# A change to a kernel

A Trainium2 kernel in Tile. Each change is traced through the code before it is run; then its result is given, and at the end why.

## The inputs

From the reference program:

~~~python
D_MODEL = 1024
BATCH = 1
SEQ = 512
DEPTH = 2
GRID_W = 64
CTX_LEN = 256
RMS_EPS = 1e-6
N_MOD = 6
RWKV_HEADS = 8
RWKV_HEAD_DIM = 64
RWKV_DIM = RWKV_HEADS * RWKV_HEAD_DIM
RWKV_DECAY_LORA = 64
RWKV_ICLR_LORA = 64
RWKV_GATE_LORA = 160
RWKV_LNX_EPS = 64e-5
GDN_HEADS = 4
GDN_HEAD_DIM = 128
GDN_DIM = GDN_HEADS * GDN_HEAD_DIM
GDN_CONV_W = 5
GDN_CHUNK = 64
ATTN_Q_HEADS = 8
ATTN_KV_HEADS = 2
ATTN_GROUP = ATTN_Q_HEADS // ATTN_KV_HEADS
ATTN_HEAD_DIM = 64
ATTN_Q_DIM = ATTN_Q_HEADS * ATTN_HEAD_DIM
ATTN_KV_DIM = ATTN_KV_HEADS * ATTN_HEAD_DIM
ATTN_BLOCK = 128
ROPE_THETA = 10000.0
N_BRANCH = 3
FFN_HIDDEN = -(-8 * D_MODEL // (3 * 256)) * 256
IN_SIZES = (3 * RWKV_DIM, 3 * GDN_DIM, GDN_DIM, ATTN_Q_DIM, 2 * ATTN_KV_DIM)
IN_DIM = 3 * RWKV_DIM + 4 * GDN_DIM + ATTN_Q_DIM + 2 * ATTN_KV_DIM
IN_SPLIT_POINTS = (3 * RWKV_DIM, 3 * RWKV_DIM + 3 * GDN_DIM, 3 * RWKV_DIM + 4 * GDN_DIM, 3 * RWKV_DIM + 4 * GDN_DIM + ATTN_Q_DIM)
~~~

The reference program's inputs, by name, type and shape:

~~~text
x: float32 [1, 512, 1024]
c: float32 [1, 1024]
ctx: float32 [1, 256, 1024]
c_ctx: float32 [1024]
ada_w: float32 [2, 1024, 6144]
ada_b: float32 [2, 6144]
norm1: float32 [2, 1024]
norm2: float32 [2, 1024]
w_in: float32 [2, 1024, 4352]
rwkv_mu_x: float32 [2, 3, 1024]
rwkv_mu_rkv: float32 [2, 3, 512]
rwkv_w0: float32 [2, 2, 512]
rwkv_w1: float32 [2, 2, 1024, 64]
rwkv_w2: float32 [2, 2, 64, 512]
rwkv_a0: float32 [2, 2, 512]
rwkv_a1: float32 [2, 2, 1024, 64]
rwkv_a2: float32 [2, 2, 64, 512]
rwkv_g1: float32 [2, 1024, 160]
rwkv_g2: float32 [2, 160, 512]
rwkv_k_k: float32 [2, 512]
rwkv_k_a: float32 [2, 512]
rwkv_r_k: float32 [2, 8, 64]
rwkv_lnx_w: float32 [2, 512]
rwkv_lnx_b: float32 [2, 512]
gdn_conv: float32 [2, 1536, 5]
gdn_w_alpha: float32 [2, 2, 1024, 4]
gdn_dt_bias: float32 [2, 2, 4]
gdn_A_log: float32 [2, 2, 4]
gdn_w_beta: float32 [2, 2, 1024, 4]
gdn_norm: float32 [2, 128]
attn_q_norm: float32 [2, 64]
attn_k_norm: float32 [2, 64]
w_up_a: float32 [2, 512, 1024]
w_up_b: float32 [2, 512, 1024]
w_up_c: float32 [2, 512, 1024]
w_gate: float32 [2, 1024, 3072]
b_gate: float32 [2, 3072]
w_out: float32 [2, 1024, 1024]
ffn_w1: float32 [2, 1024, 2816]
ffn_w3: float32 [2, 1024, 2816]
ffn_w2: float32 [2, 2816, 1024]
final_norm: float32 [1024]
~~~

## The kernel

This version passes the check below. Parts that the changes do not touch are left out, as marked.

~~~python
import math
import numpy as np
import concourse.bass as bass
import concourse.tile as tile
from concourse import mybir
F32 = mybir.dt.float32
F32R = mybir.dt.float32r
AF = mybir.ActivationFunctionType
ALU = mybir.AluOpType
AX = mybir.AxisListType
D = 1024
KT = 8
DEPTH = 2
TC, TL = 256, 512
# ... lines 15 to 24 left out
PV = {}
# ... lines 26 to 49 left out
NCO = _c
# ... lines 51 to 53 left out
def constants():
# ... lines 55 to 79 left out
    row, col = tt // GRID_W, tt % GRID_W
# ... lines 81 to 96 left out
    cb = np.zeros((128, 5))
# ... lines 98 to 104 left out
def tiles_of(w):
    L, K, M = w.shape
    return w.reshape(L, K // 128, 128, M // 128, 128).transpose(0, 3, 2, 1, 4)
def layout(i):
# ... lines 109 to 117 left out
    for nm, key in (("win", "w_in"), ("wg", "w_gate"), ("wa", "w_up_a"), ("wb", "w_up_b"), ("wc", "w_up_c"),
                    ("wo", "w_out"), ("f1", "ffn_w1"), ("f3", "ffn_w3"), ("f2", "ffn_w2")):
# ... lines 120 to 142 left out
    for nm in ("k_k", "k_a", "r_k", "lnx_w", "lnx_b"):
# ... lines 144 to 151 left out
    for nm in ("dt_bias", "A_log"):
        b, _ = PV[nm]
# ... lines 154 to 159 left out
class Prog:
# ... lines 161 to 167 left out
    def pv(self, name, i=0):
        o, _ = PV[name]
        return self.P[:, o + i:o + i + 1]
    def co(self, name, lo=0, hi=None):
        o, w = CO[name]
        return self.C[:, o + lo:o + (w if hi is None else hi)]
# ... lines 174 to 180 left out
    def load_w(self, src, kt=KT):
# ... lines 182 to 184 left out
    def mm3(self, ps, wh, wl, xh, xl, first=True, last=True):
        nc = self.nc
        nc.tensor.matmul(ps, wh, xh, start=first, stop=False)
        nc.tensor.matmul(ps, wh, xl, start=False, stop=False)
        nc.tensor.matmul(ps, wl, xh, start=False, stop=last)
    def psd(self, seg):
        n = TL if seg == "L" else TC
        return self.pp.tile([128, n], F32, name="d" + seg, tag="d" + seg, bufs=2 if seg == "L" else 1)
# ... lines 193 to 200 left out
    def build(self):
        nc, tc, A = self.nc, self.tc, self.A
        pool = lambda name, bufs=1, **k: tc.tile_pool(name=name, bufs=bufs, **k)
        with pool("cst") as cst, pool("wp", 2) as wp, pool("pp", 2, space=bass.MemoryType.PSUM) as pp, \
                pool("dr", space=bass.MemoryType.DRAM) as dr, pool("hp") as hp, pool("sb", 2) as sb:
            self.cst, self.wp, self.pp, self.dr, self.hp, self.sb = cst, wp, pp, dr, hp, sb
            C = cst.tile([128, NCO], F32, name="C")
# ... lines 208 to 237 left out
    def ada(self, l, n, pool, tag, bufs=2):
        nc, A = self.nc, self.A
        ps = self.pp.tile([128, 512], F32, name="adaps", tag=tag, bufs=2)
# ... lines 241 to 249 left out
        nc.scalar.copy(sb, ps)
        mp = self.pp.tile([128, 4, 2], F32, name="adamp", tag=tag, bufs=2)
        for m in range(4):
            nc.tensor.matmul(mp[:, m, :], sb[:, 128 * m:128 * m + 128], self.co("sel2"), start=True, stop=True)
        ob, _ = PV["ada_b"]
        b = self.Ps[l][:, ob + 4 * n:ob + 4 * n + 4].unsqueeze(2).to_broadcast([128, 4, 2])
        nc.vector.tensor_tensor(self.MODs[l][:, 4 * n:4 * n + 4, :], mp, b, ALU.add)
    def scale_vec(self, l, name, which, normname):
        nc = self.nc
        g = self.cst.tile([128, 8, 2], F32, name=f"{name}{l}")
        o, _ = PV[normname]
        nb = self.Ps[l][:, o:o + 8].unsqueeze(2).to_broadcast([128, 8, 2])
        nc.vector.scalar_tensor_tensor(g, self.MODs[l][:, 8 * which:8 * which + 8, :], 1.0, nb, ALU.add, ALU.mult)
        return g
    def rstd_from(self, dst, ps, scale, eps, post=None):
        nc = self.nc
        nc.scalar.activation(dst, ps, AF.Ln, bias=eps, scale=scale)
        nc.scalar.activation(dst, dst, AF.Exp, scale=-0.5, bias=post if post is not None else 0.0)
    def norm(self, x, n, gain, shift, hi, lo, pool, col):
        nc = self.nc
        seg = "L" if n == TL else "C"
        ps = self.psd(seg)
        for k in range(KT):
            sq = pool.tile([128, n], F32, name="sq", tag="nt" + seg)
            nc.scalar.activation(sq, x(k), AF.Square)
            nc.tensor.matmul(ps, self.co("ones"), sq, start=(k == 0), stop=(k == KT - 1))
        rs = pool.tile([128, n], F32, name="rs", tag="nr" + seg, bufs=1)
        self.rstd_from(rs, ps, 1.0 / D, self.co("cb", 0, 1))
        for k in range(KT):
            t = pool.tile([128, n], F32, name="nt", tag="nt" + seg)
            nc.vector.tensor_tensor(t, x(k), rs, ALU.mult)
            nc.vector.tensor_scalar(t, t, gain[:, k, col:col + 1], shift[:, k, col:col + 1], ALU.mult, ALU.add)
            nc.scalar.copy(hi[:, k, :], t)
            nc.gpsimd.tensor_tensor(lo[:, k, :], t, hi[:, k, :].bitcast(F32), ALU.subtract)
    def htiles(self, what):
        return {s: (self.hp.tile([128, KT, n], F32R, name=what + "h", tag="hh" + s),
                    self.hp.tile([128, KT, n], F32R, name=what + "l", tag="hl" + s)) for s, n in (("L", TL), ("C", TC))}
    def norm1(self, l, x, pool):
        G1 = self.scale_vec(l, "G1", 1, "norm1")
        self.h = self.htiles("h")
        for s, n, col in (("C", TC, 1), ("L", TL, 0)):
            xt = x[s]
            self.norm(lambda k: xt[:, k, :], n, G1, self.MODs[l][:, 0:8, :], self.h[s][0], self.h[s][1], pool, col)
    def layer(self):
        nc, tc, l = self.nc, self.tc, self.l
        self.segs = ["L"] if self.last else ["L", "C"]
        self.S12 = ["C", "L"]
        self.yd = {b: self.dr.tile([128, 4, T], F32, name=f"y{b}{l}") for b in "abc"}
        self.gd = self.dr.tile([128, 4, T], F32, name=f"g{l}")
        self.zd = self.dr.tile([128, 4, T], F32, name=f"z{l}")
        self.td = self.dr.tile([128, 24, T], F32, name=f"t{l}")
        self.hbg = self.sb.tile([128, 24], F32, name="hb", tag="hb")
        o, _ = PV["b_gate"]
# ... lines 303 to 307 left out
        with pool("sx") as self.sx:
            with pool("sl") as self.sc:
                self.lora_g()
                self.gdn_scalars()
            with pool("sa") as self.sc:
                self.attention()
            if self.stop("attn"):
                return
# ... lines 316 to 321 stand in the diff
                    u()
                for p in range(2):
                    self.units = (g_tiles(1) if p == 0 else []) + z_tiles(p)
                    if p == 1:
                        self.units += gates[:6]
                        del gates[:6]
                    self.g_begin(p)
                    n = -(-len(self.units) // 6)
                    for grp in (("C", 0), ("L", 0), ("L", 1)):
# ... lines 331 to 337 left out
        with pool("sr") as self.sc:
            self.R = {j: {} for j in range(4)}
# ... lines 340 to 343 left out
            for j in range(4):
# ... lines 345 to 350 left out
                for grp in (("C", 0), ("L", 0), ("L", 1)):
# ... lines 352 to 359 left out
    def zt(self, nm, n=TL):
        return self.sb.tile([128, TL], F32, name=nm, tag="z", bufs=4)[:, :n]
    def page(self, seg, name, tag="p", bufs=1):
        n = TL if seg == "L" else TC
        return self.sc.tile([128, n], F32, name=name, tag=tag + seg, bufs=bufs)
# ... lines 365 to 370 left out
    def gate(self, m):
# ... lines 372 to 374 left out
        for s in self.segs:
            n = TL if s == "L" else TC
            t = self.zt("tg", n)
            nc.scalar.activation(t, pg[s], AF.Tanh, bias=self.hbg[:, m:m + 1], scale=0.5)
            t0 = TC if s == "L" else 0
            nc.sync.dma_start(self.td[:, m, t0:t0 + n], t)
    def shifted(self, ps, n, width, scale, rows=128, prow=0):
# ... lines 382 to 385 left out
        nc.scalar.activation(up[:rows, width:width + n], ps[prow:prow + rows], AF.Copy, scale=scale)
        return up
    def lora(self, c0, w, mi):
        nc, sc = self.nc, self.sc
        mo, _ = PV["mu_x"]
        wt = self.wp.tile([128, 8, 128], F32, name="l1w", tag="wst")
        nc.sync.dma_start(wt[:, :, 0:w], self.A["l1"][self.l][:, :, c0:c0 + w])
        wm = self.wp.tile([128, 8, 128], F32, name="l1m", tag="wst")
        nw = 128 if w == 128 else 32
        mub = self.P[:, mo + 8 * mi:mo + 8 * mi + 8].unsqueeze(2).to_broadcast([128, 8, nw])
        if w == 128:
            nc.vector.tensor_tensor(wm, wt, mub, ALU.mult)
            nc.vector.tensor_tensor(wt, wt, wm, ALU.subtract)
            return wt, wm
        nc.vector.tensor_tensor(wm[:, :, 32:64], wt[:, :, 0:32], mub, ALU.mult)
        nc.vector.tensor_tensor(wm[:, :, 0:32], wt[:, :, 0:32], wm[:, :, 32:64], ALU.subtract)
        nc.vector.tensor_copy(wm[:, :, 64:128], wt[:, :, 32:96])
        return wm
    def mixed(self, s, psq, up, rows=128):
# ... lines 405 to 408 left out
        return z
    def lora_dense(self, wq, wm, segs):
        wh, wl = self.split(wm[:])
        ps = self.dense(wh, wl, self.h, segs)
        up = {s: self.shifted(ps[s], TL if s == "L" else TC, 1, 0.5) for s in segs}
        wh, wl = self.split(wq[:])
# ... lines 415 to 421 stand in the diff
        for s in self.S12:
            n = TL if s == "L" else TC
            self.gdn_rows(s, n, ps[s])
            if s not in self.segs:
                continue
            z = self.mixed(s, ps, self.shifted(ps[s], n, 1, 0.5, 32, 32), 32)
            nc.scalar.activation(z[0:32], z[0:32], AF.Tanh, scale=0.5)
            nc.vector.tensor_scalar(z[0:32], z[0:32], 0.5, 0.5, ALU.mult, ALU.add)
            g = sc.tile([128, n], F32R, name="ghx" + s, bufs=1)
            nc.scalar.copy(g[0:32], z[0:32])
            nc.vector.tensor_tensor(g[32:64], z[0:32], g[0:32].bitcast(F32), ALU.subtract)
            nc.scalar.copy(g[64:96], z[0:32])
            gh["x", s] = g
        wq, wm = self.lora(256, 128, 2)
        psq, up = self.lora_dense(wq, wm, self.segs)
        for s in self.segs:
            n = TL if s == "L" else TC
            z = self.mixed(s, psq, up[s])
            nc.scalar.activation(z, z, AF.Tanh, scale=0.5)
# ... lines 441 to 443 left out
            nc.scalar.copy(g, z)
            nc.gpsimd.tensor_tensor(gl, z, g[:].bitcast(F32), ALU.subtract)
            gh["g", s] = (g, gl)
        for j in range(4):
            g2 = self.g2_weights(j)
            for s in self.segs:
                n = TL if s == "L" else TC
                ps = self.psd(s)
                self.mm3(ps, g2[0], g2[1], *gh["g", s], True, False)
                nc.tensor.matmul(ps, g2[2], gh["x", s][0:96], start=False, stop=True)
                z = self.zt("gj", n)
                nc.scalar.copy(z, ps)
                t0 = TC if s == "L" else 0
                nc.sync.dma_start(self.gd[:, j, t0:t0 + n], z)
    def lora_wa(self):
        nc, l, sc = self.nc, self.l, self.sc
        self.hid = {}
        for i, what in enumerate("wa"):
# ... lines 462 to 474 left out
        o, _ = PV["w0"]
        nc.vector.tensor_scalar(self.hb2, self.P[:, o:o + 16], 0.5, None, ALU.mult)
    def r_tile(self, j, ti):
        nc, A, l = self.nc, self.A, self.l
        mo, _ = PV["mu_rkv"]
        nm = "rkv"[ti]
        segs = self.segs if nm == "r" else self.S12
        wh, wl = self.load_w(A["win"][l, 4 * ti + j])
        ps = self.dense(wh, wl, self.h, segs)
# ... lines 484 to 487 left out
        for s in segs:
# ... lines 489 to 492 left out
            t = self.page(s, nm, bufs=7)
# ... lines 494 to 509 left out
    def r_begin(self, j):
        nc, A, l, sc, R = self.nc, self.A, self.l, self.sc, self.R[j]
# ... lines 512 to 514 left out
        self.S = sc.tile([128, 2, 64], F32, name="S", tag="S", bufs=3)
# ... lines 516 to 522 left out
    def inverse(self, MT):
        nc, sc, pp = self.nc, self.sc, self.pp
# ... lines 525 to 531 left out
        L, X = i1("Lm", 272), i1("X", 272)
# ... lines 533 to 554 left out
        for o in range(2):
            W = sc.tile([128, 16, 2, 16], F32, name="W", tag="i2", bufs=6)
            src = sq(X).rearrange("p i j -> p j i") if o == 0 else sq(X)
# ... lines 558 to 576 left out
        TT = sc.tile([128, 8, 64], F32, name="TT", tag="TT", bufs=2)
        nc.vector.tensor_tensor(TT, mm(Y2, XB2), XB2, ALU.add)
        return TT
    def r_group(self, j, seg, g):
        nc, l, sc, pp = self.nc, self.l, self.sc, self.pp
        outs = seg in self.segs
        final = seg == "L" and g == 1
        base = (lambda d: 0) if seg == "C" else (lambda d: 256 * (g if d == 0 else 1 - g))
        K = {nm: self.R[j].get((nm, seg)) for nm in ("r", "k", "v", "kk", "o", "ks")}
        rows = lambda h: slice(64 * h, 64 * h + 64)
# ... lines 587 to 589 left out
        e2 = lambda nm: sc.tile([128, 2, 256], F32, name=nm, tag="e2", bufs=4)
        cs, aa = e2("cs"), e2("aa")
        for d in range(2):
            ps = pp.tile([128, 2, 256], F32, name="lps", tag="sp", bufs=2)
            for i, nm in enumerate("wa"):
                hid = self.hid[nm, seg][rows(d), base(d):base(d) + 256]
                nc.tensor.matmul(ps[:, i, :], self.wa2[rows(d), i, :], hid, start=True, stop=True)
            for i, dst in enumerate((cs, aa)):
                src = ps[:, i, :] if d == 0 else ps[:, i, ::-1]
                nc.scalar.activation(dst[:, d, :], src, AF.Tanh, bias=self.hb2[:, 8 * i + 4 * d + j:8 * i + 4 * d + j + 1], scale=0.5)
# ... lines 600 to 604 left out
        c4 = lambda ap: ap.rearrange("p (c t) -> p c t", t=64)
        nc.scalar.activation(EC[:, :, :, 1:65], cs[:].rearrange("p d (c t) -> p d c t", t=64), AF.Exp, scale=-KAPPA)
        EL = sc.tile([128, 2, 4], F32, name="EL", tag="EL", bufs=2)
        nc.gpsimd.tensor_copy(EL, EC[:, :, :, 64])
        Ei = e2("Ei")
        nc.scalar.activation(Ei, cs, AF.Exp, scale=KAPPA)
        kd = e2("kd")
        nc.vector.tensor_scalar(kd, aa, self.ka2[:, 0:1], self.ka2[:, 1:2], ALU.mult, ALU.add)
        AR = sc.tile([128, 2, 4, 2, 64], F32, name="AR", tag="AR", bufs=2)
        BK = sc.tile([128, 2, 9, 64], F32, name="BK", tag="BK", bufs=1)
        for d in range(2):
            nc.vector.tensor_tensor(kd[:, d, :], kd[:, d, :], sl(K["k"], d), ALU.mult)
            nc.vector.scalar_tensor_tensor(aa[:, d, :], aa[:, d, :], 1.0, sl(K["kk"], d), ALU.add, ALU.mult)
            nc.vector.tensor_tensor(AR[:, d, :, 0, :], c4(sl(K["kk"], d)), EC[:, d, :, 0:64], ALU.mult)
            if outs:
                nc.vector.tensor_tensor(AR[:, d, :, 1, :], c4(sl(K["r"], d)), EC[:, d, :, 1:65], ALU.mult)
                ks = sl(K["ks"], d)
                if (seg == "C" and d == 0) or (seg == "L" and g == 0):
# ... lines 623 to 631 left out
        MT = sc.tile([128, 4, 2, 64], F32, name="MT", tag="MT", bufs=1)
        LK = sc.tile([128, 4, 2, 64], F32, name="LK", tag="LK", bufs=2)
        INC = sc.tile([128, 2, 4, 2, 64], F32, name="INC", tag="INC", bufs=2)
        na = 2 if outs else 1
        bc = lambda nm, r: self.co(nm)[r].unsqueeze(1).to_broadcast([r.stop - r.start, 4, 64])
        for s2 in range(0, 4, 2):
            for h in range(2):
                ps = pp.tile([128, 4, 128], F32, name="aps", tag="sp", bufs=2)
                for st in (s2, s2 + 1):
                    for d in range(2):
                        nc.tensor.matmul(ps[:, 2 * (st - s2) + d, 0:64 * na], bk(h, d, st),
                                         AR[rows(h), d, st, 0:na].rearrange("p a t -> p (a t)"), start=True, stop=True)
                m = lambda ap: ap.rearrange("p a b t -> p (a b) t")
                nc.vector.tensor_tensor(m(MT[rows(1 - h), s2:s2 + 2]), ps[rows(1 - h), :, 0:64], bc("mS", rows(1 - h)), ALU.mult)
                nc.vector.tensor_tensor(m(LK[rows(h), s2:s2 + 2]), ps[rows(h), :, 0:64], bc("mS", rows(h)), ALU.mult)
                if outs:
                    nc.vector.tensor_tensor(m(INC[:, h, s2:s2 + 2]), ps[:, :, 64:128], bc("mI", slice(0, 128)), ALU.mult)
        BT = sc.tile([128, 2, 8, 64], F32, name="BT", tag="BT", bufs=2)
        for h in range(2):
            ps = pp.tile([128, 8, 64], F32, name="tps", tag="sp", bufs=2)
            for c in range(8):
                nc.tensor.transpose(ps[:, c, :], bk(h, c // 4, c % 4), self.co("ident")[rows(h), rows(h)])
            nc.scalar.copy(BT[:, h], ps)
        UV = sc.tile([128, 4, 2, 2, 64], F32, name="UV", tag="UV", bufs=2)
        vr = sc.tile([128, 256], F32, name="vr", tag="vr", bufs=1)
        nc.gpsimd.tensor_copy(vr, sl(K["v"], 1))
        for d in range(2):
            ps = pp.tile([128, 4, 128], F32, name="tpv", tag="sp", bufs=2)
            src = sl(K["v"], 0) if d == 0 else vr
            for c in range(4):
                nc.tensor.transpose(ps[0:64, c, :], src[:, 64 * c:64 * c + 64], self.co("ident"))
            for h in range(2):
                nc.scalar.copy(UV[rows(h), :, d, h, :], ps[0:64, :, rows(h)])
        TT = self.inverse(MT[:].rearrange("p s d t -> p (s d) t"))
        for st in range(4):
            S = self.S
# ... lines 668 to 676 stand in the diff
            for d in range(2):
                for h in range(2):
                    r = rows(1 - h)
                    nc.tensor.matmul(U[r, d, :], TT[r, 2 * st + d, :], Xs[r, d, :], start=True, stop=True)
            nc.scalar.copy(UV[rows(1), st, :, 0, :], U[rows(1)])
            nc.vector.tensor_copy(UV[rows(0), st, :, 1, :], U[rows(0)])
            if not (final and st == 3):
                SP = pp.tile([128, 2, 64], F32, name="SP", tag="ch")
                for d in range(2):
                    for h in range(2):
                        nc.tensor.matmul(SP[rows(h), d, :], BT[:, h, 4 * d + st, :], UV[:, st, d, h, :], start=True, stop=True)
                S2 = sc.tile([128, 2, 64], F32, name="S", tag="S", bufs=3)
                nc.vector.tensor_tensor(S2, SP, S, ALU.add)
                for d in range(2):
                    nc.vector.tensor_scalar(S2[:, d, :], S2[:, d, :], EL[:, d, st:st + 1], None, ALU.mult)
                self.S = S2
            if outs:
# ... lines 694 to 702 stand in the diff
                    if first:
                        nc.scalar.copy(dst, O[:, d, :])
                    else:
                        nc.vector.tensor_tensor(dst, O[:, d, :], dst, ALU.add)
    def r_out(self, j):
        nc, l, sc, A = self.nc, self.l, self.sc, self.A
        brk = sc.tile([128, 128], F32, name="brk", tag="brk", bufs=1)
        nc.vector.tensor_scalar(brk, self.co("bo"), self.pv("r_k", j), None, ALU.mult)
        for s in self.segs:
            n = TL if s == "L" else TC
            o = self.R[j]["o", s]
            self.dump(f"o{j}{s}{l}", o)
            t0 = TC if s == "L" else 0
            ps = self.psd(s)
            nc.tensor.matmul(ps, self.co("bo64"), o, start=True, stop=True)
            nc.vector.tensor_tensor(o, o, ps, ALU.subtract)
            sq = self.zt("osq", n)
            nc.scalar.activation(sq, o, AF.Square)
            ps2 = self.psd(s)
            nc.tensor.matmul(ps2, self.co("bo64"), sq, start=True, stop=True)
            rs = self.zt("ors", n)
            self.rstd_from(rs, ps2, 1.0, self.co("cb", 1, 2))
            nc.vector.tensor_tensor(o, o, rs, ALU.mult)
            nc.vector.tensor_scalar(o, o, self.pv("lnx_w", j), self.pv("lnx_b", j), ALU.mult, ALU.add)
            ks = self.R[j]["ks", s]
            nc.gpsimd.tensor_tensor(ks, ks, self.R[j]["r", s], ALU.mult)
            ps3 = self.psd(s)
            nc.tensor.matmul(ps3, brk, ks, start=True, stop=True)
            bv = self.zt("bv", n)
            nc.vector.tensor_tensor(bv, ps3, self.R[j]["v", s], ALU.mult)
            nc.gpsimd.tensor_tensor(o, o, bv, ALU.add)
            nc.sync.dma_start(self.yd["a"][:, j, t0:t0 + n], o)
    def g2_weights(self, j):
# ... lines 736 to 740 left out
        lo = self.sc.tile([128, 128], F32R, name="g2l", tag="g2l", bufs=2)
        nc.scalar.copy(h[:, 0, :], wa[:, 0, :])
        nc.gpsimd.tensor_tensor(lo, wa[:, 0, :], h[:, 0, :].bitcast(F32), ALU.subtract)
        nc.scalar.copy(h[0:32, 1, :], wa[0:32, 1, :])
        nc.scalar.copy(h[32:64, 1, :], wa[0:32, 1, :])
        nc.vector.tensor_tensor(h[64:96, 1, :], wa[0:32, 1, :], h[0:32, 1, :].bitcast(F32), ALU.subtract)
        return h[:, 0, :], lo, h[0:96, 1, :]
# ... lines 748 to 754 stand in the diff
        y = self.zt("gy")
        nc.scalar.activation(y[r, :n], ps[r], AF.Identity, bias=self.pv("dt_bias")[r])
        e = self.zt("ge")
        nc.scalar.activation(e[r, :n], y[r, :n], AF.Abs)
        nc.scalar.activation(e[r, :n], e[r, :n], AF.Exp, scale=-1.0)
        nc.scalar.activation(e[r, :n], e[r, :n], AF.Ln, bias=self.co("cb", 3, 4)[r])
        nc.vector.scalar_tensor_tensor(e[r, :n], y[r, :n], 0.0, e[r, :n], ALU.max, ALU.add)
        ea = self.sb.tile([128, 1], F32, name="ea", tag="ea")
# ... lines 763 to 771 stand in the diff
        def select(out, h, typ, mov):
            for d in range(2):
# ... lines 774 to 782 stand in the diff
                    for d in range(2):
                        nc.tensor.matmul(ps[64 * d:64 * d + 64, c0 + c, i, :], R[r, 64 * c:64 * c + 64],
                                         self.co("x16")[r, 8 * d:8 * d + 8], start=True, stop=True)
            nc.vector.tensor_copy(GL[r, c0:c0 + nch], self.GC[s][r, 63::64])
        small = lambda nm: self.sx.tile([128, 12, 4], F32, name=nm, bufs=1)
        self.gcT, self.btT, self.eg, self.nbe, self.ekl = (small(x) for x in ("gcT", "btT", "eg", "nbe", "ekl"))
        nc.vector.tensor_copy(self.gcT, ps[:, :, 0, 0:4])
        nc.vector.tensor_copy(self.btT, ps[:, :, 1, 4:8])
        self.bth = small("bth")
        nc.vector.tensor_scalar(self.bth, self.btT, 0.5, None, ALU.mult)
        nc.scalar.activation(self.eg, self.gcT, AF.Exp)
        nc.vector.scalar_tensor_tensor(self.nbe, self.eg, -1.0, self.btT, ALU.mult, ALU.mult)
        ps2 = pp.tile([128, 12, 12], F32, name="glp", tag="sp", bufs=2)
        for h in range(4):
            select(ps2[:, h, :], h, 0, GL[r])
            for d in range(2):
                one = self.co("ident")[r, 64 + 32 * d + h:65 + 32 * d + h].to_broadcast([40, 128])
                nc.tensor.matmul(ps2[:, 4 + 2 * h + d, :], one, GL[r], start=True, stop=True)
        nc.vector.tensor_tensor(self.ekl, ps2[:, 0:4, :].rearrange("p h s -> p s h"), self.gcT, ALU.subtract)
        nc.scalar.activation(self.ekl, self.ekl, AF.Exp)
        self.egl = self.sx.tile([128, 8, 12], F32, name="egl", bufs=1)
        nc.scalar.activation(self.egl, ps2[:, 4:12, :], AF.Exp)
    def g_tile(self, p, hh, typ):
        nc, A, l, sc, G = self.nc, self.A, self.l, self.sc, self.G[p]
# ... lines 807 to 812 stand in the diff
                G["kq", hh, s] = sc.tile([128, n // 64, 2, 64], F32, name="KQ", tag="KQ" + s, bufs=4 if s == "L" else 3)
        segs = self.S12 if nm in "kv" else self.segs
        wh, wl = self.load_w(A["win"][l, 12 + 4 * typ + h])
        ps = self.dense(wh, wl, self.h, segs)
        for s in segs:
            n = TL if s == "L" else TC
            up = self.shifted(ps[s], n, 2, 1.0)
            tap = lambda i: self.P[:, co + (4 * typ + h) * 5 + i:co + (4 * typ + h) * 5 + i + 1]
            a = self.zt("ca", n)
            nc.vector.tensor_scalar(a, up[:, 0:n], tap(0), None, ALU.mult)
            for i in range(1, 5):
                nc.vector.scalar_tensor_tensor(a, up[:, i:i + n], tap(i), a, ALU.mult, ALU.add)
            t = self.zt("ct", n)
            nc.scalar.activation(t, a, AF.Tanh, scale=0.5)
            if nm == "v":
# ... lines 828 to 840 stand in the diff
        pz = self.dense(wh, wl, self.h, self.segs)
        for s in self.segs:
            n = TL if s == "L" else TC
            t = self.zt("gz", n)
            nc.scalar.activation(t, pz[s], AF.Tanh, scale=0.5)
            nc.vector.scalar_tensor_tensor(t, t, 1.0, pz[s], ALU.add, ALU.mult)
            t0 = TC if s == "L" else 0
            nc.sync.dma_start(self.zd[:, h, t0:t0 + n], t)
    def g_begin(self, p):
        sc = self.sc
        for s in self.segs:
            self.G[p]["o", s] = sc.tile([128, 2, TL if s == "L" else TC], F32, name="go", tag="go" + s, bufs=1)
        self.S = sc.tile([128, 2, 2, 128], F32, name="GS", tag="GS", bufs=2)
        self.nc.gpsimd.memset(self.S, 0.0)
    def g_group(self, p, seg, g):
        nc, l, sc, pp = self.nc, self.l, self.sc, self.pp
        outs = seg in self.segs
        final = seg == "L" and g == 1
        s0 = 0 if seg == "C" else 4 + 4 * g
# ... lines 860 to 924 stand in the diff
                                               VB[:, hh, st, :], ALU.mult, ALU.add)
            U = pp.tile([128, 2, 128], F32, name="GU", tag="ch")
            for hh in range(2):
                for d in range(2):
                    r = rows(d)
                    nc.tensor.matmul(U[r, hh, :], TT[r, 4 * hh + st, :], X[r, hh, :], start=True, stop=True)
            Us = sc.tile([128, 2, 128], F32, name="GUs", tag="GX", bufs=4)
# ... lines 932 to 963 stand in the diff
                    if d == 1:
# ... lines 965 to 973 stand in the diff
        nc.vector.tensor_scalar(gn, self.pv("gdn_norm"), 0.5, None, ALU.mult)
        for hh in range(2):
            for s in self.segs:
                n = TL if s == "L" else TC
                o = self.G[p]["o", s][:, hh, :]
                sq = self.zt("yq", n)
                nc.scalar.activation(sq, o, AF.Square)
                ps = self.psd(s)
                nc.tensor.matmul(ps, self.co("ones"), sq, start=True, stop=True)
                self.rstd_from(sq, ps, 1.0 / 128, self.co("cb", 0, 1))
# ... lines 984 to 987 left out
    def attention(self):
        nc, A, l, pp = self.nc, self.A, self.l, self.pp
        sa = self.sc
        if True:
# ... lines 992 to 994 left out
            for i, nm in enumerate(("cos", "sin")):
                o, w = CO[nm]
                nc.sync.dma_start(rope[:, i, :], A["co"][:, o:o + w])
            rows = lambda h: slice(64 * h, 64 * h + 64)
            def normed(ps, s, gain, dst):
                n = TL if s == "L" else TC
                zt = lambda nm: self.zt(nm, n)
                sq = zt("aq")
                nc.scalar.copy(dst, ps)
                nc.scalar.activation(sq, ps, AF.Square)
                pn = self.pp.tile([128, 512], F32, name="pn", tag="sp", bufs=2)[:, :n]
                nc.tensor.matmul(pn, self.co("bo64"), sq, start=True, stop=True)
                self.rstd_from(sq, pn, 1.0, self.co("cb", 0, 1))
                if s == "C":
                    nc.vector.scalar_tensor_tensor(dst, dst, gain, sq, ALU.mult, ALU.mult)
                    return
                q = zt("an")
                nc.vector.scalar_tensor_tensor(q, dst, gain, sq, ALU.mult, ALU.mult)
                pr = self.pp.tile([128, 512], F32, name="pr", tag="sp", bufs=2)
                nc.tensor.matmul(pr, self.co("rot"), q, start=True, stop=True)
                nc.gpsimd.tensor_tensor(dst, q, rope[:, 0, :], ALU.mult)
                t = zt("at")
                nc.vector.tensor_tensor(t, pr, rope[:, 1, :], ALU.mult)
                nc.vector.tensor_tensor(dst, dst, t, ALU.add)
            tok = {"C": slice(0, TC), "L": slice(TC, T)}
# ... lines 1020 to 1025 left out
            for kv in range(2):
                k1 = sa.tile([128, T], F32R, name=f"k1{kv}", bufs=1)
                k2 = sa.tile([65, T], F32R, name=f"k2{kv}", bufs=1)
                for h in range(2):
                    nc.scalar.copy(k1[rows(h)], kall[rows(kv)])
                nc.vector.tensor_tensor(k2[0:64], kall[rows(kv)], k1[rows(kv)].bitcast(F32), ALU.subtract)
                nc.scalar.activation(k2[64:65], kall[0:1], AF.Copy, scale=0.0, bias=1.0)
                K1.append(k1)
                K2.append(k2)
# ... lines 1035 to 1037 left out
            for s in self.S12:
                nc.scalar.copy(vall[:, tok[s]], ps[s])
            Vh = sa.tile([128, 6, 2, 3, 64], F32R, name="Vh", bufs=1)
            Vl = sa.tile([128, 6, 2, 3, 64], F32R, name="Vl", bufs=1)
            on = self.co("ones")[:, 0:64].unsqueeze(1).to_broadcast([128, 12, 64])
# ... lines 1043 to 1045 left out
            for lo, hi in ((0, 4), (4, 6)):
                pt = pp.tile([128, 4, 128], F32, name="vtp", tag="sp", bufs=2)
                for c in range(lo, hi):
                    nc.tensor.transpose(pt[:, c - lo, :], vall[:, 128 * c:128 * c + 128], self.co("ident"))
                src = pt[:, 0:hi - lo, :].rearrange("p c (k d) -> p c k d", d=64)
# ... lines 1051 to 1060 left out
            def ready(hp, h, s):
# ... lines 1062 to 1071 left out
                for qt in range(n // 128):
                    parts = [("L", 0, 512), ("C", 512, 768)] if nk == 6 else [("C", 0, 256)]
                    for i, (sg, a, b) in enumerate(parts):
                        sp = self.psd(sg)
# ... lines 1076 to 1082 left out
                    nc.tensor.matmul(pm[:, 128 * qt:128 * qt + 128], mx[:, qt:qt + 1], self.co("ident"), start=True, stop=True)
                nc.scalar.activation(q2[64:65], pm[:, :n], AF.Copy, scale=-1.0)
                yield q1, q2
            def attend(hp, h, s, q1, q2, other):
# ... lines 1087 to 1092 left out
                for c in range(nk):
                    kc = slice(128 * c, 128 * c + 128)
                    sp = pp.tile([128, 512], F32, name="st", tag="sp", bufs=2)[:, :n]
# ... lines 1096 to 1126 left out
    def tail(self):
# ... lines 1128 to 1131 left out
        S2 = self.MOD[:, 24:32, :]
# ... lines 1133 to 1228 left out
                    nc.tensor.matmul(ps, self.co("ones"), sq, start=(k == 0), stop=(k == KT - 1))
# ... lines 1230 to 1235 left out
def kernel(**inputs):
# ... lines 1237 to 1240 left out
    A = {k[3:]: nc.dram_tensor(k, v.shape, F32, kind="ExternalInput").ap() for k, v in arrays.items()}
# ... lines 1242 to 1247 left out
~~~

## The check

Each version is built for the chip and then run in the instruction-level simulator with its race detector on. The run must end, and the outputs must be finite and agree with the reference within bounds. A version can fail by a data race, a semaphore race, a deadlock, NaN or inf, wrong values, a read of memory that it has not written, or a refusal by the build. The simulator fills memory that was never written with NaN and refuses most reads of bytes that still belong to an earlier tile. Tile gives a tile its slot at its first write; tiles of one tag take their slots in the order in which the code first writes them, while other ready work may be reordered; a deadlock over slots is found when the kernel is built.

## Change 1, to the kernel above

~~~diff
--- before.py
+++ after.py
@@ -316,6 +316,7 @@
             gates = [lambda m=m: self.gate(m) for m in range(24)]
             with pool("sg") as self.sc:
                 self.G = {0: {}, 1: {}}
+                self.g_norms = []
                 g_tiles = lambda p: [lambda p=p, hh=hh, t=t: self.g_tile(p, hh, t) for hh in range(2) for t in (1, 0, 2)]
                 z_tiles = lambda p: [lambda h=2 * p + hh: self.z_tile(h) for hh in range(2)]
                 for u in g_tiles(0):
@@ -415,7 +416,7 @@
         return self.dense(wh, wl, self.h, segs), up
     def lora_g(self):
         nc, A, l, sc = self.nc, self.A, self.l, self.sc
-        self.GC, self.BR, gh = {}, {}, {}
+        self.GC, self.BR, self.rw, self.re, gh = {}, {}, {}, {}, {}
         wm = self.lora(384, 96, 2)
         wh, wl = self.split(wm[:])
         ps = self.dense(wh, wl, self.h, self.S12)
@@ -668,9 +669,9 @@
             X = pp.tile([128, 2, 64], F32, name="Xp", tag="ch")
             for d in range(2):
                 for h in range(2):
-                    o = X[rows(1 - h), d, :]
-                    nc.tensor.matmul(o, AR[rows(h), d, st, 0, :], S[rows(h), d, :], start=True, stop=False)
-                    nc.tensor.matmul(o, LK[rows(h), st, d, :], UV[rows(h), st, d, h, :], start=False, stop=True)
+                    nc.tensor.matmul(X[rows(1 - h), d, :], LK[rows(h), st, d, :], UV[rows(h), st, d, h, :], start=True, stop=False)
+                for h in range(2):
+                    nc.tensor.matmul(X[rows(1 - h), d, :], AR[rows(h), d, st, 0, :], S[rows(h), d, :], start=False, stop=True)
             Xs = sc.tile([128, 2, 64], F32, name="Xs", tag="Xs", bufs=2)
             nc.vector.tensor_copy(Xs, X)
             U = pp.tile([128, 2, 64], F32, name="Up", tag="ch")
@@ -694,9 +695,9 @@
                 O = pp.tile([128, 2, 64], F32, name="Op", tag="ch")
                 for d in range(2):
                     for h in range(2):
-                        o = O[rows(h), d, :]
-                        nc.tensor.matmul(o, UV[:, st, d, h, :], INC[:, h, st, d, :], start=True, stop=False)
-                        nc.tensor.matmul(o, S[rows(h), d, :], AR[rows(h), d, st, 1, :], start=False, stop=True)
+                        nc.tensor.matmul(O[rows(h), d, :], S[rows(h), d, :], AR[rows(h), d, st, 1, :], start=True, stop=False)
+                    for h in range(2):
+                        nc.tensor.matmul(O[rows(h), d, :], UV[:, st, d, h, :], INC[:, h, st, d, :], start=False, stop=True)
                 for d in range(2):
                     dst = sl(K["o"], d)[:, 64 * st:64 * st + 64]
                     first = g == 0 if seg == "L" else st < 2
@@ -748,7 +749,7 @@
     def gdn_rows(self, s, n, ps):
         nc, sc = self.nc, self.sc
         r, ra, rb = slice(64, 104), slice(64, 96), slice(96, 104)
-        BR = self.sx.tile([128, n], F32, name="br" + s, bufs=1)
+        BR = sc.tile([128, n], F32, name="br" + s, bufs=1)
         nc.scalar.activation(BR[ra], ps[ra], AF.Tanh, scale=0.5)
         nc.scalar.activation(BR[rb], ps[rb, ::-1], AF.Tanh, scale=0.5)
         nc.vector.tensor_scalar(BR[r], BR[r], 0.5, 0.5, ALU.mult, ALU.add)
@@ -763,9 +764,18 @@
         nc.scalar.activation(ea, self.pv("A_log"), AF.Exp)
         for rr, src in ((ra, e[ra, :n]), (rb, e[rb, :n][:, ::-1])):
             nc.vector.tensor_scalar(y[rr, :n], src, ea[rr], -1.0, ALU.mult, ALU.mult)
-        GC = self.sx.tile([128, n], F32, name="gc" + s, bufs=1)
+        GC = sc.tile([128, n], F32, name="gc" + s, bufs=1)
         nc.vector.tensor_tensor_scan(GC[r], self.co("rm")[r, :n], y[r, :n], 0.0, ALU.mult, ALU.add)
         self.GC[s], self.BR[s] = GC, BR
+        nc.scalar.activation(e[r, :n], GC[r], AF.Exp)
+        self.rw[s] = self.dr.tile([2, 2, 2, 2, n], F32, name=f"rw{s}{self.l}")
+        self.re[s] = self.dr.tile([2, 2, 2, n], F32, name=f"re{s}{self.l}")
+        for d in range(2):
+            for p in range(2):
+                i = 64 + 32 * d + 2 * p
+                nc.sync.dma_start(self.rw[s][d, p, 0], GC[i:i + 2])
+                nc.sync.dma_start(self.rw[s][d, p, 1], BR[i + 4:i + 6])
+                nc.sync.dma_start(self.re[s][p, d], e[i:i + 2, :n])
     def gdn_scalars(self):
         nc, A, sc, pp, l = self.nc, self.A, self.sc, self.pp, self.l
         r = slice(64, 104)
@@ -774,9 +784,8 @@
                 i = 64 + 32 * d + 4 * typ + h
                 one = self.co("ident")[r, i:i + 1].to_broadcast([40, 64])
                 nc.tensor.matmul(out[64 * d:64 * d + 64], one, mov, start=True, stop=True)
-        self.select = select
         ps = pp.tile([128, 12, 2, 8], F32, name="tsp", tag="sp", bufs=2)
-        GL = self.sx.tile([128, 12], F32, name="GL", bufs=1)
+        GL = sc.tile([128, 12], F32, name="GL", bufs=1)
         for s, c0, nch in (("C", 0, 4), ("L", 4, 8)):
             for c in range(nch):
                 for i, R in enumerate((self.GC[s], self.BR[s])):
@@ -807,6 +816,7 @@
         co, _ = PV["conv"]
         h = 2 * p + hh
         nm = "qkv"[typ]
+        later = []
         if nm == "k":
             for s in self.S12:
                 n = TL if s == "L" else TC
@@ -828,13 +838,19 @@
                 v = G["v", hh, s] = self.page(s, "gv", tag="gv", bufs=4)
                 nc.vector.scalar_tensor_tensor(v, t, 1.0, a, ALU.add, ALU.mult)
                 continue
-            nc.vector.scalar_tensor_tensor(a, t, 1.0, a, ALU.add, ALU.mult)
-            nc.scalar.activation(t, a, AF.Square)
-            pn = self.psd(s)
-            nc.tensor.matmul(pn, self.co("ones"), t, start=True, stop=True)
-            self.rstd_from(t, pn, 0.25, self.co("cb", 0, 1), self.co("cb", 2, 3) if nm == "q" else self.co("cb", 4, 5))
             c4 = lambda t: t.rearrange("p (c t) -> p c t", t=64)
-            nc.vector.tensor_tensor(G["kq", hh, s][:, :, 1 - typ, :], c4(a), c4(t), ALU.mult)
+            dst = G["kq", hh, s][:, :, 1 - typ, :]
+            nc.vector.scalar_tensor_tensor(dst, c4(t), 1.0, c4(a), ALU.add, ALU.mult)
+            nc.scalar.activation(c4(t), dst, AF.Square)
+            later.append((s, n, dst, t))
+        for f in self.g_norms:
+            f()
+        self.g_norms = [lambda x=x: self.g_norm(nm, *x) for x in later]
+    def g_norm(self, nm, s, n, dst, t):
+        pn = self.psd(s)
+        self.nc.tensor.matmul(pn, self.co("ones"), t, start=True, stop=True)
+        self.rstd_from(t, pn, 0.25, self.co("cb", 0, 1), self.co("cb", 2, 3) if nm == "q" else self.co("cb", 4, 5))
+        self.nc.vector.tensor_tensor(dst, dst, t.rearrange("p (c t) -> p c t", t=64), ALU.mult)
     def z_tile(self, h):
         nc, A = self.nc, self.A
         wh, wl = self.load_w(A["win"][self.l, 24 + h])
@@ -860,65 +876,69 @@
         rows = lambda d: slice(64 * d, 64 * d + 64)
         base = lambda d: 0 if seg == "C" else 256 * (g if d == 0 else 1 - g)
         na = 2 if outs else 1
-        kq, vv = {}, {}
+        rv = lambda ap, d: ap if d == 0 else ap[:, ::-1, ::-1]
+        o = 0 if seg == "C" else 256 * g
+        gb = sc.tile([128, 2, 2, 256], F32, name="gb", tag="gb", bufs=2)
+        for d in range(2):
+            nc.sync.dma_start(gb[rows(d)].rearrange("p a h t -> p (a h) t"), self.rw[seg][d, p, :, :, o:o + 256].rearrange("a h t -> (a h) t").unsqueeze(0).to_broadcast([64, 4, 256]))
+        c4 = lambda t: t.rearrange("p (c t) -> p c t", t=64)
+        kq, vv, kc = {}, {}, {}
         for hh in range(2):
-            c0 = base(0) // 64
-            kq[hh, 0] = self.G[p]["kq", hh, seg][:, c0:c0 + 4]
-            vv[hh, 0] = self.G[p]["v", hh, seg][:, base(0):base(0) + 256]
-            kr = sc.tile([128, 4, 2, 64], F32, name="kr", tag="kr", bufs=4)
-            c1 = base(1) // 64
-            nc.gpsimd.tensor_copy(kr[:, :, 0:na], self.G[p]["kq", hh, seg][:, c1:c1 + 4, 0:na][:, ::-1, :, ::-1])
-            kq[hh, 1] = kr
-            vr = sc.tile([128, 256], F32, name="gvr", tag="gvr", bufs=2)
-            nc.gpsimd.tensor_copy(vr, self.G[p]["v", hh, seg][:, base(1):base(1) + 256][:, ::-1])
-            vv[hh, 1] = vr
-        gb = [pp.tile([128, 2, 4, 64], F32, name="gb", tag="sp", bufs=2) for _ in range(2)]
-        for typ, R in enumerate((self.GC[seg], self.BR[seg])):
-            o = 0 if seg == "C" else 256 * g
+            for d in range(2):
+                c0 = base(d) // 64
+                kq[hh, d] = self.G[p]["kq", hh, seg][:, c0:c0 + 4]
+                vv[hh, d] = c4(self.G[p]["v", hh, seg][:, base(d):base(d) + 256])
+        if outs:
+            qe = sc.tile([128, 2, 2, 256], F32, name="qe", tag="qe", bufs=2)
+            nc.sync.dma_start(qe[:].rearrange("p a h t -> p (a h) t"), self.re[seg][p, :, :, o:o + 256].rearrange("a h t -> (a h) t").unsqueeze(0).to_broadcast([128, 4, 256]))
             for hh in range(2):
-                self.select(gb[typ][:, hh], 2 * p + hh, typ, R[64:104, o:o + 256])
-        e2 = lambda nm: sc.tile([128, 2, 4, 64], F32, name=nm, tag="e2", bufs=2)
+                for d in range(2):
+                    nc.gpsimd.tensor_tensor(c4(qe[:, d, hh]), c4(qe[:, d, hh]), rv(kq[hh, d][:, :, 1, :], d), ALU.mult)
+        for hh in range(2):
+            kc[hh] = sc.tile([128, 4, 2, 64], F32, name="kc", tag="kc", bufs=4)
+            nc.scalar.copy(kc[hh][:, :, 0], kq[hh, 0][:, :, 0, :])
+            nc.scalar.copy(kc[hh][:, :, 1], rv(kq[hh, 1][:, :, 0, :], 1))
         sv = lambda t, n: t[:, s0:s0 + 4, 2 * p:2 * p + 2].rearrange("p s h -> p h s").unsqueeze(3).to_broadcast([128, 2, 4, n])
-        f3 = lambda t: t[:].rearrange("p h s t -> p (h s) t")
-        df = e2("df")
-        nc.vector.tensor_tensor(df, gb[0], sv(self.gcT, 64), ALU.subtract)
+        df, F = (gb[:, i].rearrange("p h (s t) -> p h s t", t=64) for i in range(2))
+        f3 = lambda t: t.rearrange("p h s t -> p (h s) t")
+        mask = lambda nm: self.co(nm).unsqueeze(1).to_broadcast([128, 8, 64])
+        nc.vector.tensor_tensor(df, df, sv(self.gcT, 64), ALU.subtract)
         nc.vector.tensor_scalar(df, df, 0.0, None, ALU.min)
         nc.scalar.activation(df, df, AF.Exp)
-        F = e2("F")
-        nc.gpsimd.tensor_tensor(f3(F), f3(df), self.co("nmS").unsqueeze(1).to_broadcast([128, 8, 64]), ALU.mult)
-        nc.vector.tensor_tensor(F, gb[1], F, ALU.mult)
-        MT = sc.tile([128, 2, 4, 64], F32, name="GMT", tag="MT", bufs=1)
-        AT = sc.tile([128, 2, 4, 64], F32, name="AT", tag="LK", bufs=2)
+        nc.vector.tensor_tensor(F, F, df, ALU.mult)
+        nc.gpsimd.tensor_tensor(f3(F), f3(F), mask("nmS"), ALU.mult)
         if outs:
-            nc.gpsimd.tensor_tensor(f3(df), f3(df), self.co("mI").unsqueeze(1).to_broadcast([128, 8, 64]), ALU.mult)
+            nc.gpsimd.tensor_tensor(f3(df), f3(df), mask("mI"), ALU.mult)
+        MT, AT = F, df
         for hh in range(2):
-            ps = pp.tile([128, 4, 128], F32, name="kkp", tag="sp", bufs=2)
+            ps = pp.tile([128, 4, 2, 64], F32, name="kkp", tag="sp", bufs=2)
             for st in range(4):
                 for d in range(2):
-                    nc.tensor.matmul(ps[rows(d), st, 0:64 * na], kq[hh, d][:, st, 0, :],
-                                     (kq[hh, 0][:, st, 0:na].rearrange("p a t -> p (a t)") if d==0 else self.G[p]['kq',hh,seg][:, base(1)//64+3-st, 0:na, ::-1]), start=True, stop=True)
-            nc.vector.tensor_tensor(MT[:, hh], ps[:, :, 0:64], F[:, hh], ALU.mult)
+                    c = st if d == 0 else 3 - st
+                    mv = kq[hh, d][:, c, 0:na]
+                    nc.tensor.matmul(ps[rows(d), st, 0:na], kc[hh][:, st, d], mv if d == 0 else mv[:, :, ::-1], start=True, stop=True)
+            nc.vector.tensor_tensor(MT[:, hh], ps[:, :, 0], F[:, hh], ALU.mult)
             if outs:
-                nc.vector.tensor_tensor(AT[:, hh], ps[:, :, 64:128], df[:, hh], ALU.mult)
+                nc.vector.tensor_tensor(AT[:, hh], ps[:, :, 1], df[:, hh], ALU.mult)
         KD = sc.tile([128, 2, 4, 128], F32, name="KD", tag="BT", bufs=2)
         VB = sc.tile([128, 2, 4, 128], F32, name="VB", tag="UV", bufs=2)
         for hh in range(2):
             h = 2 * p + hh
-            for dst, sca, src in ((KD, self.ekl, lambda d, st: kq[hh, d][:, st, 0, :]),
-                                  (VB, self.bth, lambda d, st: vv[hh, d][:, 64 * st:64 * st + 64])):
-                for d in range(2):
-                    ps = pp.tile([128, 4, 128], F32, name="gtp", tag="sp", bufs=2)
-                    for st in range(4):
-                        nc.tensor.transpose(ps[0:64, st, :], src(d, st), self.co("ident"))
-                    b = sca[rows(d), s0:s0 + 4, h:h + 1].to_broadcast([64, 4, 128])
-                    nc.vector.tensor_tensor(dst[rows(d), hh], ps[0:64], b, ALU.mult)
-        TT = self.inverse(MT[:].rearrange("p h s t -> p (h s) t"))
+            vc = sc.tile([128, 4, 2, 64], F32, name="vc", tag="vc", bufs=1)
+            for d in range(2):
+                nc.gpsimd.tensor_copy(vc[:, :, d], rv(vv[hh, d], d))
+            for dst, sca, src in ((KD, self.ekl, kc[hh]), (VB, self.bth, vc)):
+                ps = pp.tile([128, 4, 128], F32, name="gtp", tag="sp", bufs=2)
+                for st in range(4):
+                    nc.tensor.transpose(ps[:, st, :], src[:, st].rearrange("p d t -> p (d t)"), self.co("ident"))
+                nc.vector.tensor_tensor(dst[:, hh], ps, sca[:, s0:s0 + 4, h:h + 1].to_broadcast([128, 4, 128]), ALU.mult)
+        TT = self.inverse(f3(MT))
         for st in range(4):
             S = self.S
             KS = pp.tile([128, 2, 128], F32, name="KS", tag="ch")
             for hh in range(2):
                 for d in range(2):
-                    nc.tensor.matmul(KS[rows(d), hh, :], kq[hh, d][:, st, 0, :], S[:, d, hh, :], start=True, stop=True)
+                    nc.tensor.matmul(KS[rows(d), hh, :], kc[hh][:, st, d], S[:, d, hh, :], start=True, stop=True)
             X = sc.tile([128, 2, 128], F32, name="GX", tag="GX", bufs=4)
             for hh in range(2):
                 nc.vector.scalar_tensor_tensor(X[:, hh], KS[:, hh], self.nbe[:, s0 + st, 2 * p + hh:2 * p + hh + 1],
@@ -932,32 +952,22 @@
             nc.scalar.copy(Us, U)
             if not (final and st == 3):
                 S2 = sc.tile([128, 2, 2, 128], F32, name="GS", tag="GS", bufs=2)
+                SP = pp.tile([128, 2, 2, 128], F32, name="GSP", tag="ch")
                 for d in range(2):
-                    SP = pp.tile([128, 2, 128], F32, name="GSP", tag="ch")
                     for hh in range(2):
-                        nc.tensor.matmul(SP[:, hh, :], KD[rows(d), hh, st, :], Us[rows(d), hh, :], start=True, stop=True)
+                        nc.tensor.matmul(SP[:, d, hh, :], KD[rows(d), hh, st, :], Us[rows(d), hh, :], start=True, stop=True)
+                for d in range(2):
                     for hh in range(2):
                         i = 2 * (2 * p + hh) + d
                         nc.vector.scalar_tensor_tensor(S2[:, d, hh, :], S[:, d, hh, :], self.egl[:, i, s0 + st:s0 + st + 1],
-                                                       SP[:, hh, :], ALU.mult, ALU.add)
+                                                       SP[:, d, hh, :], ALU.mult, ALU.add)
                 self.S = S2
             if outs:
-                QS = pp.tile([128, 2, 128], F32, name="QS", tag="ch")
+                OT = pp.tile([128, 2, 2, 64], F32, name="OT", tag="ch")
                 for hh in range(2):
                     for d in range(2):
-                        nc.tensor.matmul(QS[rows(d), hh, :], kq[hh, d][:, st, 1, :], S[:, d, hh, :], start=True, stop=True)
-                Qs = sc.tile([128, 2, 128], F32, name="GQs", tag="GX", bufs=4)
-                for hh in range(2):
-                    nc.scalar.activation(Qs[:, hh], QS[:, hh], AF.Copy, scale=self.eg[:, s0 + st, 2 * p + hh:2 * p + hh + 1])
-                AU = pp.tile([128, 2, 128], F32, name="AU", tag="ch")
-                for hh in range(2):
-                    for d in range(2):
-                        r = rows(d)
-                        nc.tensor.matmul(AU[r, hh, :], AT[r, hh, st, :], Us[r, hh, :], start=True, stop=True)
-                nc.vector.tensor_tensor(Qs, AU, Qs, ALU.add)
-                OT = pp.tile([128, 2, 128], F32, name="OT", tag="ch")
-                for hh in range(2):
-                    nc.tensor.transpose(OT[:, hh, :], Qs[:, hh, :], self.co("ident"))
+                        nc.tensor.matmul(OT[:, hh, d], S[:, d, hh, :], qe[:, d, hh, 64 * st:64 * st + 64], start=True, stop=False)
+                        nc.tensor.matmul(OT[:, hh, d], Us[rows(d), hh, :], AT[rows(d), hh, st, :], start=False, stop=True)
                 for d in range(2):
                     a = base(d) + (64 * st if d == 0 else 192 - 64 * st)
                     dst = self.G[p]["o", seg][:, :, a:a + 64]
@@ -965,9 +975,9 @@
                         dst = dst[:, :, ::-1]
                     first = g == 0 if seg == "L" else st < 2
                     if first:
-                        nc.scalar.copy(dst, OT[:, :, rows(d)])
+                        nc.scalar.copy(dst, OT[:, :, d])
                     else:
-                        nc.vector.tensor_tensor(dst, OT[:, :, rows(d)], dst, ALU.add)
+                        nc.vector.tensor_tensor(dst, OT[:, :, d], dst, ALU.add)
     def g_out(self, p):
         nc, l, sc, A = self.nc, self.l, self.sc, self.A
         gn = self.sb.tile([128, 1], F32, name="gn", tag="gn")
~~~

### Trace

**Step 1. The hunks.**
- 316: adds the list `self.g_norms`.
- 415: adds dicts `rw`, `re`.
- 668: `X` (PSUM, tag `ch`): `LK·UV` now starts, `AR·S` ends; both `h` run side by side.
- 694: `O` (`ch`): `S·AR` starts, `UV·INC` ends.
- 748, 763: `BR`, `GC` move from pool `sx` to `sl`; `e` becomes exp(GC); twelve DMAs per segment fill DRAM tiles `rw`, `re`.
- 774: `self.select` removed; `GL` moves to `sl`.
- 807, 828: q/k normalisation deferred into `g_norm`, which keeps `t` (tag `z`, 4 slots) alive.
- 860: `kr`, `gvr`, PSUM `gb`, `e2` go; SBUF `gb`, `qe`, `kc`, `vc` arrive; `MT`, `AT` alias `gb`; transposes become 128 wide.
- 932: `SP` becomes one `[128,2,2,128]` tile for both `d`; `QS`, `AU` replaced by two matmuls into `OT` `[128,2,2,64]`.
- 965: reads `OT[:, :, d]`.

**Step 2. Accumulation flags in `X` and `O`.** Does a second `start=True` clear an open group? The Trainium skill, "PSUM — Partial Sum Buffer", states that the first-matmul flag clears written-bits of the bank only on the quadrants it writes. For d=0 in `X`, h=0 starts on partitions 64–127 and h=1 on 0–63 (in `O` the other way round), so the quadrants are disjoint. Both closing matmuls find their bits set and add. For d=1 the starts clear bits over finished d=0 columns, whose data stays. The sums are right for both tiles.

**Step 3. Row tiles in `X`.** The same page states that TensorE writes from different row tiles must not meet in one bank, and that the measured collision is per bank × quadrant. Order for d=0:
- LK h0: rows 0–63 into partitions 64–127.
- LK h1: rows 64–127 into 0–63.
- AR h0: rows 0–63 into 64–127.
- AR h1: rows 64–127 into 0–63.

Each quadrant is only ever written from one row tile. The `U` loop and the new `kkp` and `KS` matmuls (full 128 rows, column tiles differ) also keep to this.

**Step 4. Row tiles in `O`.** Partitions `rows(h)` get `S[rows(h)]` (64 rows), then `UV[:, st, d, h, :]` (128 rows). The full-array matmul overlaps the 64-row tile in rows, so these are not disjoint row tiles. The old code paired the same two sizes on the same partitions in the other order. A fault here is not shown by the printed lines.

**Step 5. `SP` in `g_group`.** Size: 2·2·128·4 = 2048 bytes per partition, exactly one bank, and `ch` slots are padded to a bank, so space holds. The line is `nc.tensor.matmul(SP[:, d, hh, :], KD[rows(d), hh, st, :], Us[rows(d), hh, :], start=True, stop=True)`. First trip, group ("C",0), st=0:
- d=0, hh=0: rows 0–63, partitions 0–127, bytes 0–511.
- d=0, hh=1: rows 0–63, bytes 512–1023.
- d=1, hh=0: rows 64–127, partitions 0–127, bytes 1024–1535.
- d=1, hh=1: rows 64–127, bytes 1536–2047.

Does anything separate the second from the third? They are neighbours on TensorE. Their output bytes are disjoint, so no data dependency links them, and Tile gives two TensorE instructions in one bank queue order only. The d=1 operands `KD` and `Us` are the same tiles d=0 waited on; `nc.scalar.copy(Us, U)` writes both halves at once, so no later wait arises. The removed line `SP = pp.tile([128, 2, 128], ...)` inside `for d` gave each row tile its own tile, so its own bank. The Trainium skill, "TensorE: Matmul & The Clock Gate", states that matmuls on different row groups run concurrently, starting about 4 ns apart, though they begin and end in program order. Two row tiles therefore write the same bank on all four quadrants with nothing ordering them. This occurs on every step except `final and st == 3`, starting with layer 0, p=0.

**Step 6. `OT`.** 1024 bytes, one bank. Flags: each `(hh, d)` group opens and closes before the next start, so sums hold. The order is full-row `S·qe`, 64-row `Us·AT` (rows 0–63), full-row, 64-row (rows 64–127). A full-row matmul stands between the two half tiles; this is a weaker suspicion than step 5 and comes later in program order. Values: out[v,t] = Σ_k S[k,v]·q[k,t]·exp(GC) + Σ_s Us[s,v]·AT[s,t], equal to the transposed old `AU + eg·QS`.

**Step 7. Staging through DRAM.** The old selector row was `64 + 32*d + 4*typ + h` with h = 2p+hh. New: `GC[i:i+2]` with i = 64+32d+2p, and `BR[i+4:i+6]`, which match. The highest row is 96+2+5 = 103, inside `slice(64, 104)`. `rw[d,p]` is `(a,h,t)` and `gb` is `(a,h,t)` on `rows(d)`. `re[p]` is `(d,hh,t)` and `qe[:, d, hh]` agrees. `gdn_rows` runs for both of `S12`, so all six plus two sub-blocks of a segment are written before any read. The offset `o = 256*g` serves both directions because the d=1 rows are stored reversed: for g=0, reversed positions 0–255 are tokens 511–256, and `base(1)` = 256. Sources repeat by broadcast, destinations name each element once.

**Step 8. Pool moves.** `GC`, `BR`, `GL` are read in `gdn_rows` and `gdn_scalars`, both inside `pool("sl")`; `self.select`, the later reader, is removed.

**Step 9. Deferred norms.** Unit order per p: (hh0: k, q, v), (hh1: k, q, v). A k tile's norm runs at the end of the q tile, q's at the end of the v tile, which leaves `g_norms` empty. The lambda keeps each call's own `nm`. The loop interleaving units with groups (lines 331–337) is left out.

Slots of `z`: k leaves `t_C`, `t_L` held. The q tile takes `a`, `t` (4 held); `a` frees after the `scalar_tensor_tensor`; the second segment needs `a` (4 held) and then `t`, a fifth: held are k's two, q's first `t`, and the new `a`. The fifth waits for a k `t` to be released by `g_norm`. That needs `pn = self.psd(s)`. For "L" there are two `dL` slots: q's `ps["L"]` frees after `shifted`, which uses its own buffer, whose allocation is left out. k's norm depends only on k data and a free `psd` slot, and ready work may be reordered, so it releases a slot. Its `pn` follows q's dense tile in tag order, and that dense tile is consumed by `shifted` without a `z` slot as far as printed. The same count applies to the v tile. No cycle follows from the printed lines, but the margin is zero.

**Step 10. Reversals and aliases.** `rv` reverses chunk and token, as the old `kr` did. `mv[:, :, ::-1]` at c = 3−st equals the old moving operand. `F = BR·df·nmS` is formed before `df` is masked by `mI`. Transposing `kc[hh][:, st]` as `(d t)` puts direction d on partitions 64d.., matching `ekl` and `bth`. GpSimd operands are all SBUF. `kc`: two per group in four slots.

**Step 11. Space.** Added per partition: `gb` 8192, `qe` 8192, `kc` 8192, `vc` 2048 = 26624 bytes. Removed: `kr` 8192, `gvr` 2048, `e2` 4096, `MT` 2048, `LK` 4096, plus 6144 of `GC`/`BR` from `sx` = 26624. The total in this phase is unchanged.

**Step 12. Weighing.** Values, first writes and space close. A slot deadlock on `z` or a build refusal of the broadcast DMAs would come first, yet neither follows from the printed lines. The merged `SP` has two row tiles writing one bank on the same quadrants, unordered on every schedule, first in group ("C",0), st=0. The forecast is a PSUM bank conflict reported as a data race.

Verdict before the run: it fails with a data race (chance of passing: 17 in 100).

### Result

The version failed with a data race.

~~~text
PsumBankConflict: PSUM bank conflict (core 0): PE WRITE(GSP_3595) and the earlier PE WRITE(GSP_3595) both use PSUM bank 5, partitions 0-31, and nothing orders them: the earlier instruction is PE instruction #1734 and engine PE is only synchronized with PE instructions through #1729. PSUM collision: two Tensor Engine matmuls from different row tiles (stationary operands at SBUF partitions 0 and 64, tiling mode 64x128) write the same PSUM bank quadrant (partitions 0-127 and 0-127) without ordering. The PE array runs different row tiles of one tiling mode concurrently; on trn2 this is NRT error 1004 (PSUM_COLLISION) at 4 or more fp32 columns per matmul and silently wrong sums at 1-2 columns.
Prior Instruction I-3597 :  PE Matmult out=[dt.float32@GSP_3595_set+128:[[512, 128], [1, 128]]] in=[dt.float32@GUs_3592_set+128:[[256, 64], [1, 128]], dt.float32@KD_3411_set+512:[[1024, 64], [1, 128]]] start_tensor_calc=True stop_tensor_calc=True tile_size=(64, 128) tile_position=(0, 0) 
Current Instruction I-3598 :  PE Matmult out=[dt.float32@GSP_3595_set+256:[[512, 128], [1, 128]]] in=[dt.float32@GUs_3592_set+16384:[[256, 64], [1, 128]], dt.float32@KD_3411_set+65536:[[1024, 64], [1, 128]]] start_tensor_calc=True stop_tensor_calc=True tile_size=(64, 128) tile_position=(64, 0) 
~~~

## Trying a fix

Step 5 found it: I-3597 is the d=0, hh=1 product at +128, I-3598 the d=1, hh=0 product at +256, both in GSP_3595, bank 5. Each d needs its own bank; step 6's OT mixes the same row tiles and is split likewise.

~~~diff
--- before.py
+++ after.py
@@ -953,20 +953,20 @@
             if not (final and st == 3):
                 S2 = sc.tile([128, 2, 2, 128], F32, name="GS", tag="GS", bufs=2)
-                SP = pp.tile([128, 2, 2, 128], F32, name="GSP", tag="ch")
+                SP = [pp.tile([128, 2, 128], F32, name="GSP", tag="ch") for _ in range(2)]
                 for d in range(2):
                     for hh in range(2):
-                        nc.tensor.matmul(SP[:, d, hh, :], KD[rows(d), hh, st, :], Us[rows(d), hh, :], start=True, stop=True)
+                        nc.tensor.matmul(SP[d][:, hh, :], KD[rows(d), hh, st, :], Us[rows(d), hh, :], start=True, stop=True)
                 for d in range(2):
                     for hh in range(2):
                         i = 2 * (2 * p + hh) + d
                         nc.vector.scalar_tensor_tensor(S2[:, d, hh, :], S[:, d, hh, :], self.egl[:, i, s0 + st:s0 + st + 1],
-                                                       SP[:, d, hh, :], ALU.mult, ALU.add)
+                                                       SP[d][:, hh, :], ALU.mult, ALU.add)
                 self.S = S2
             if outs:
-                OT = pp.tile([128, 2, 2, 64], F32, name="OT", tag="ch")
+                OT = [pp.tile([128, 2, 64], F32, name="OT", tag="ch") for _ in range(2)]
                 for hh in range(2):
                     for d in range(2):
-                        nc.tensor.matmul(OT[:, hh, d], S[:, d, hh, :], qe[:, d, hh, 64 * st:64 * st + 64], start=True, stop=False)
-                        nc.tensor.matmul(OT[:, hh, d], Us[rows(d), hh, :], AT[rows(d), hh, st, :], start=False, stop=True)
+                        nc.tensor.matmul(OT[d][:, hh, :], S[:, d, hh, :], qe[:, d, hh, 64 * st:64 * st + 64], start=True, stop=False)
+                        nc.tensor.matmul(OT[d][:, hh, :], Us[rows(d), hh, :], AT[rows(d), hh, st, :], start=False, stop=True)
                 for d in range(2):
                     a = base(d) + (64 * st if d == 0 else 192 - 64 * st)
@@ -976,7 +976,7 @@
                     first = g == 0 if seg == "L" else st < 2
                     if first:
-                        nc.scalar.copy(dst, OT[:, :, d])
+                        nc.scalar.copy(dst, OT[d])
                     else:
-                        nc.vector.tensor_tensor(dst, OT[:, :, d], dst, ALU.add)
+                        nc.vector.tensor_tensor(dst, OT[d], dst, ALU.add)
     def g_out(self, p):
         nc, l, sc, A = self.nc, self.l, self.sc, self.A
~~~

Two live tiles of tag ch hold different banks, so the d=0 and d=1 row tiles no longer meet in one; a reused slot waits for its readers. Space is unchanged: every ch slot is one padded bank. The pair SP, then the pair OT, fills exactly two slots, and each tile's readers need no third, so no slot deadlock should follow. The remaining risk is wrong values or a later race elsewhere that the first stop hid. Chance of passing: 80 in 100.

The patched version passed the check.

The run confirms that the check accepts one `SP` and one `OT` tile per direction; no chip ran the patched version. It cures the fault, since opposite row tiles write different banks. It gives up the single `SP` tile, and on a step that has `SP` tiles an `OT` can now have to wait for one of them to free its slot. The `OT` split was not tested alone, so its need is unproven.

## Why change 1 failed

The rule stands in the message and in the Trainium skill, "PSUM — Partial Sum Buffer": different row tiles of one tiling mode may not write one bank quadrant unordered. Before the change, `SP = pp.tile([128, 2, 128], ...)` inside `for d` gave each direction its own tile and bank.

A chip would meet the fault: that page reports error 1004 at 4 or more fp32 columns per matmul, and these write 128.

The trace in hindsight. The forecast before the first run was right, and step 5 decided it with its second and third matmuls. Step 7 is false in "all six plus two sub-blocks": the twelve DMAs of a segment write eight sub-blocks of `rw` and four of `re`. Step 9 is false in "The same count applies to the v tile": the v branch releases both `a` and `t` after its `scalar_tensor_tensor`, so each of its segments needs only these two beside q's two held `t`, four slots and no fifth. Step 11 is false in "The total in this phase is unchanged": its list of removed bytes omits `GL`, 48 bytes of data.

Step 9 rested on the left-out lines of `shifted` and of the interleaving loop. The first run reached `GSP`, so the build found no `z` slot cycle, space shortage or DMA refusal. Step 6's doubt about one `OT` for both directions was never put to a run: the first stopped earlier, and the patched version splits that tile. The patched version keeps a full-row and a 64-row matmul in each `OT` bank, and keeps step 4's `O`; the simulator accepted both.

To carry over. When a PSUM tile is hoisted out of a loop or merged, list for each matmul into it the start partition and row count of its operands and its output partitions. Two different row tiles of one tiling mode that write a common quadrant of one bank need separate tiles, or a wait or an explicit drain that orders them, even when their columns are disjoint; queue order is not enough.
